# A change to a kernel

A Trainium2 kernel in Tile. Each change is traced through the code before it is run; then its result is given, and at the end why.

## The inputs

From the reference program:

~~~python
D_MODEL = 2048
BATCH = 1
SEQ = 256
DEPTH = 1
A_HEAD_DIM = 128
A_WIDTH = D_MODEL // 2
A_HEADS = A_WIDTH // A_HEAD_DIM
A_CHUNK = 64
B_HEAD_DIM = 128
B_WIDTH = D_MODEL // 2
B_HEADS = B_WIDTH // B_HEAD_DIM
Q_BLOCK = 128
D_FF = -(-(8 * D_MODEL) // (3 * 256)) * 256
N_IN = 4 * A_WIDTH + 3 * B_WIDTH + B_HEADS + 2 * D_MODEL
RMS_EPS = 1e-6
CHUNK = 64
N_META = 16
D_RWKV = 1024
RWKV_HEAD = 64
N_RWKV_HEADS = D_RWKV // RWKV_HEAD
D_DECAY_LORA = 64
D_AAA_LORA = 64
D_CONV = 1024
CONV_GROUP = 64
CONV_WIDTH = 3
LNX_EPS = 64e-5
RW_COLS = 4 * D_RWKV + D_DECAY_LORA + D_AAA_LORA
CV_COLS = 4 * D_CONV
IN_COLS = RW_COLS + CV_COLS
D_MIX = D_RWKV + D_CONV
_drawn_inputs = setup_inputs
def setup_inputs(seed=0):
    out = dict(first_inputs(seed))
    for name, value in second_inputs(seed + 1).items():
        if name != "x":
            out[name + "_2"] = value
    return out
def setup_inputs(seed=0):
    import zlib
    import numpy as np
    out = dict(_drawn_inputs(seed))
    spreads = {}
    factors = {'hgrn_norm_w': 4.455,
     'norm_mix_post': 2.983,
     'norm_ffn_pre': 3.057,
     'norm_ffn_post': 13.102,
     'w_lora_up_2': 5.448,
     'a0_2': 7.629,
     'k_k_2': 200.0,
     'k_a_2': 5.451,
     'lnx_g_2': 19.465,
     'lnx_b_2': 200.0,
     'b_fox_f': 5.033}
    for name, (base, spread) in spreads.items():
        noise = np.random.default_rng([zlib.crc32(name.encode()), seed]).standard_normal(out[name].shape)
        drawn = base * np.exp(spread * noise) if base else spread * noise
        out[name] = __import__('jax').numpy.asarray(drawn.astype(out[name].dtype))
    for name, factor in factors.items():
        out[name] = (out[name] * factor).astype(out[name].dtype)
    return out
~~~

## The kernel

This version passes the check below. Parts that the changes do not touch are left out, as marked.

~~~python
import math
from contextlib import ExitStack
import concourse.bass as bass
import concourse.tile as tile
from concourse import mybir
from concourse._compat import with_exitstack
from concourse.masks import make_identity
F32 = mybir.dt.float32
F32R = mybir.dt.float32r
U8 = mybir.dt.uint8
AF = mybir.ActivationFunctionType
ALU = mybir.AluOpType
AX = mybir.AxisListType
P = 128
D = 2048
S = 256
NM = 16
L = S + NM
KT = D // P
DFF = 5632
NH = 8
RMS_EPS = 1e-6
LNX_EPS = 64e-5
NEG = -1.0e30
WCH = 1024
EMH = math.exp(-0.5)
RATE2 = 1.2
def bc(ap, n):
    return ap.unsqueeze(len(ap.shape)).to_broadcast(list(ap.shape) + [n])
def bc_mid(ap, n):
    s = list(ap.shape)
    return ap.unsqueeze(1).to_broadcast([s[0], n] + s[1:])
# ... lines 33 to 41 left out
):
    nc = tc.nc
    pe, act, dve, pool = nc.tensor, nc.scalar, nc.vector, nc.gpsimd
    PSUM = bass.MemoryType.PSUM
    const = ctx.enter_context(tc.tile_pool(name="const", bufs=1))
    wpool = ctx.enter_context(tc.tile_pool(name="wpool", bufs=4))
    apool = ctx.enter_context(tc.tile_pool(name="apool", bufs=1))
    ps_acc = ctx.enter_context(tc.tile_pool(name="ps_acc", bufs=6, space=PSUM))
    ps_mix = ctx.enter_context(tc.tile_pool(name="ps_mix", bufs=2, space=PSUM))
    dram = ctx.enter_context(tc.tile_pool(name="dram", bufs=1, space=bass.MemoryType.DRAM))
    def acc_bank():
        b = ps_acc.tile([P, 512], F32, name="acc")
        return b
    def mix_bank():
        b = ps_mix.tile([P, 512], F32, name="mx")
        return b
    queue = []
    credit = [0.0]
    def step():
        while queue:
            try:
                return next(queue[0]) or 1.0
            except StopIteration:
                queue.pop(0)
        return 0.0
    def pump(n):
        credit[0] = min(credit[0] + n, n)
        with ExitStack() as es:
            if behind[0] is not None:
                for ins in splits[-1 - behind[0]]:
                    es.enter_context(tc.issue_after(ins.ins))
            while queue and credit[0] > 0.0:
                credit[0] -= step()
    def drain():
        while queue:
            step()
# ... lines 78 to 80 left out
    def split(hi, lo, src):
        return (
            act.copy(hi, src),
            dve.tensor_tensor(lo, src, hi.bitcast(F32), ALU.subtract),
        )
    AHEAD = 3
# ... lines 87 to 93 left out
    def plan_super(w2, c0, ncol, kts, ch=2):
        for k in range(0, len(kts), ch):
            plan.append((w2, kts[k], min(ch, len(kts) - k), c0, ncol))
    def plan_cols(w2, c0, ncol, kts, width=512, ch=2):
        for c in range(c0, c0 + ncol, width):
            plan_super(w2, c, min(width, c0 + ncol - c), kts, ch)
    def load_chunk():
        w2, k0, nk, c0, ncol = plan[pos[0]]
        pos[0] += 1
        st = wpool.tile([P, WCH], F32, name="st", bufs=3)
        n = nk * ncol
        nc.sync.dma_start(
            st[:, :n].rearrange("p (k n) -> p k n", n=ncol),
            w2[k0 * P:(k0 + nk) * P, c0:c0 + ncol].rearrange("(k p) n -> p k n", p=P),
        )
        loaded.append((st[:, :n], ncol))
    def issue_chunk():
# ... lines 111 to 116 left out
        else:
            wh, wl = (wpool.tile([P, WCH], F32R, name=name)[:, :st.shape[1]] for name in ("wh", "wl"))
# ... lines 119 to 123 left out
    def next_chunk(k0, c0, ncol):
        _, pk, nk, pc, pn = plan[pos[1]]
        assert (pk, pc, pn) == (k0, c0, ncol), (plan[pos[1]], k0, c0, ncol)
        pos[1] += 1
        while len(splits) < min(len(plan), pos[1] + AHEAD):
            issue_chunk()
        return nk, ready.pop(0)
# ... lines 131 to 157 left out
    def total(dst, ps):
        act.copy(dst, ps[:, 1, :])
        return dve.tensor_tensor(dst, ps[:, 0, :], dst, ALU.add)
    def scaled(dst, ps, row):
        total(dst, ps)
        dve.tensor_tensor(dst, dst, row, ALU.mult)
# ... lines 164 to 199 left out
    FC = 344
    OUT1_KT = list(range(8, 12)) + list(range(4)) + list(range(12, KT))
    OUT2_KT = list(range(4, 8))
    ALL_KT = list(range(KT))
# ... lines 204 to 224 left out
    ident = const.tile([P, P], F32)
    make_identity(nc, ident)
    ones = const.tile([P, P], F32)
    dve.memset(ones, 1.0)
    eps_t = const.tile([P, 2], F32)
# ... lines 230 to 232 left out
    kpool = ctx.enter_context(tc.tile_pool(name="kpool", bufs=1, side="right"))
    mixers = ExitStack()
    cb1 = mixers.enter_context(tc.tile_pool(name="cb1", bufs=1, side="right"))
    tpool = mixers.enter_context(tc.tile_pool(name="tpool", bufs=1, side="right"))
    def T(i, dt=F32):
        t = tpool.tile([P, 2048], dt, name=f"t{i}")
        return t
    def T8(i, dt=F32):
        return T(i, dt).rearrange("p (k t) -> p k t", t=S)
    def T4(i):
        return T(i, F32R).rearrange("p (k a t) -> p k a t", a=2, t=S)
    scr_stack = ExitStack()
    scr = scr_stack.enter_context(tc.tile_pool(name="scr", bufs=2, side="right"))
    x2d = x[0]
    prow = scr.tile([P, 2, P], F32, name="prow", tag="qe1", bufs=1)
    pcol = const.tile([P, 2, P], F32)
# ... lines 249 to 251 left out
    def add_rows(key, ap, g):
        n = ap.shape[0]
        nc.gpsimd.dma_start(prow[fill[g]:fill[g] + n, g, :], ap)
        rows[key] = (g, fill[g])
        fill[g] += n
    def r128(ap):
        return ap.rearrange("(n p) -> n p", p=P)
    def pv(key, i, n=1):
        g, o = rows[key]
        return pcol[:, g, o + i:o + i + n]
    def param_cols(g):
        b = mix_bank()
        pe.transpose(b[:, :P], prow[:, g, :], ident)
        dve.tensor_copy(pcol[:, g, :], b[:, :P])
    xt = [T(i) for i in (6, 7)]
    def load_x(c0, n):
        for tb in range(2):
            cs = slice(c0, c0 + n)
            nc.sync.dma_start(xt[tb][:, cs], x2d[tb * P:(tb + 1) * P, cs])
    pre_row = scr.tile([16, P], F32, name="pre_row", tag="qe0", bufs=1)
# ... lines 272 to 283 left out
    pre_col = cb1.tile([P, 16], F32)
# ... lines 285 to 287 left out
    def operand(n=S):
        t = apool.tile([P, KT, 2, n], F32R, name="opnd")
        return t
    def split_pair(t, src):
        return split(t[:, :, 0, :], t[:, :, 1, :], src)
    ah = operand()
    def x_pair(kp):
        b = mix_bank()
        for j in range(2):
            for tb in range(2):
                k = 2 * kp + j
                pe.transpose(
                    b[:, j * S + tb * P:j * S + (tb + 1) * P], xt[tb][:, k * P:(k + 1) * P], ident
                )
        bv = b.rearrange("p (k t) -> p k t", t=S)
        h = scr.tile([P, 2, S], F32, name="hq", tag="lg")
        dve.tensor_tensor(h, bv, bc(pre_col[:, 2 * kp:2 * kp + 2], S), ALU.mult)
        hold[:] = split_pair(ah[:, 2 * kp:2 * kp + 2], h)
# ... lines 306 to 310 left out
    def h_ops0(k):
        while x_pairs[0] < min(KT // 2, k // 2 + 3):
            x_pair(x_pairs[0])
            x_pairs[0] += 1
        return h_ops(k)
    def h_ops(k):
        return ah[:, k]
    def h_tok(k, tb):
        return ah[:, k]
    ssq = cb1.tile([P, 2], F32)
    rst = cb1.tile([P, 2], F32)
    rr1 = cb1.tile([P, S], F32, name="rr1")
    dg = cb1.tile([P, S], F32)
    dg_last = [None]
    def inv_norm(dst, src):
        q = act.activation(dst, src, AF.Sqrt, scale=1.0 / D, bias=eps_r)
        dve.reciprocal(dst, dst)
        return q
    def spread(r2):
        dg_last[0] = dve.tensor_tensor(
            dg.rearrange("p (b t) -> p b t", t=P), bc_mid(ident, 2), bc(r2, P), ALU.mult
        )
        b = mix_bank()
        pe.matmul(b[:, :S], ones, dg, start=True, stop=True)
        return b[:, :S]
    def token_sums(b, parts):
        for tb in range(2):
            for i, t in enumerate(parts):
                pe.matmul(
                    b[:, tb:tb + 1], t[:, tb * P:(tb + 1) * P], ones[:, 0:1],
                    start=i == 0, stop=i == len(parts) - 1,
                )
    def row_scales():
        xsq = T(2)
        for tb in range(2):
            act.activation(xsq, xt[tb], AF.Square, accum_out=ssq[:, tb:tb + 1])
            yield
        inv_norm(rst, ssq)
        for _ in range(2):
            yield
        act.copy(rr1, spread(rst))
# ... lines 352 to 355 left out
    bfox = cb1.tile([P, NH], F32)
# ... lines 357 to 365 left out
    cmask = cb1.tile([P, P], F32)
# ... lines 367 to 371 left out
    up_f = const.tile([P, P], F32)
# ... lines 373 to 377 left out
    LEVELS = [16, 8, 4, 2, 1]
    lmask = cb1.tile([P, len(LEVELS), P], U8)
    def block_upper(lev):
        nb = P // lev
        bd = scr.tile([P, P], F32, name="bd", tag="z")
# ... lines 383 to 394 left out
    def level_masks():
        prev = block_upper(32)
        for li, lev in enumerate(LEVELS):
            bd = block_upper(lev)
            mt = scr.tile([P, P], F32, name="mt", tag="pt")
# ... lines 400 to 409 left out
    e127 = cb1.tile([P, P], F32)
    pool.memset(e127, 0.0)
    pool.memset(e127[:, P - 1:P], 1.0)
    lbt = cb1.tile([P, 5, NH], F32)
    omu = const.tile([P, 33], F32)
    oka = const.tile([P, 8], F32)
# ... lines 416 to 431 left out
    def feat_section(c0, evac):
        for s in range(2):
            feat_super(c0 + 512 * s, 512, KT, h_ops0, S, lambda i, ps, s=s: evac(4 * s + i, ps))
# ... lines 435 to 439 left out
    fz = cb1.tile([P, 5, 2, NH], F32)
    def ev_bv(s, tb, ps):
        n = min(FC, 1024 - FC * s)
        act.activation(bv[:, tb, FC * s:FC * s + n], ps[:, :n], AF.Copy, scale=rst[:, tb:tb + 1])
        if n < FC:
            act.activation(fz[:, 0, tb, :], ps[:, n:], AF.Copy, scale=rst[:, tb:tb + 1])
# ... lines 446 to 452 left out
    def pipeline(stages, n):
        for t in range(n + len(stages) - 1):
            for i in reversed(range(len(stages))):
                if 0 <= t - i < n:
                    stages[i](t - i)
                    yield
    exp_last = [None]
    def fox():
# ... lines 461 to 468 left out
        for tb in range(2):
            pe.transpose(b[:NH, tb * P:(tb + 1) * P], fz[:, 4, tb, :], ident)
        fc = scr.tile([NH, 2, S], F32, name="fc", tag="qe0", bufs=1)
        dve.memset(fc[:, 0, :], 1.0)
        dve.tensor_tensor_scan(fc[:, 1, :], fc[:, 0, :], b[:NH, :S], 0.0, ALU.mult, ALU.add)
        fc_dram = dram.tile([NH, S], F32, name="fc_dram")
# ... lines 475 to 479 left out
        def scores(hd):
            b = banks[hd] = mix_bank()
            pe.matmul(b[:, 0:P], bq[:, hd, 0:P], bk[:, hd, 0:P], start=True, stop=True)
            pe.matmul(b[:, P:3 * P], bq[:, hd, P:S], bk[:, hd, :], start=True, stop=True)
        def maxima(hd):
            b = banks.pop(hd)
            lg = lgs[hd] = scr.tile([P, 3 * P], F32, name="lg", tag="lg")
# ... lines 487 to 490 left out
            st8 = sts[hd] = scr.tile([P, 8], F32, name="st8")
# ... lines 492 to 498 left out
        def normalise(hd):
            lg, st8 = lgs[hd], sts.pop(hd)
            dve.reciprocal(st8[:, 6:8], st8[:, 4:6])
            dve.tensor_scalar(lg[:, 0:P], lg[:, 0:P], st8[:, 6:7], None, ALU.mult)
            dve.tensor_scalar(lg[:, P:], lg[:, P:], st8[:, 7:8], None, ALU.mult)
        def turn(hd):
            lg = lgs.pop(hd)
            b = mix_bank()
            for j in range(3):
                pe.transpose(b[:, j * P:(j + 1) * P], lg[:, j * P:(j + 1) * P], ident)
            pt = pts[hd] = scr.tile([P, 3 * P], F32, name="pt", tag="pt")
            act.copy(pt, b[:, :3 * P])
        def values(hd):
            pt = pts.pop(hd)
            b = mix_bank()
            pe.matmul(b[:, :S], bv[:, 0, hd * P:(hd + 1) * P], pt[:, 0:S], start=True, stop=False)
            pe.matmul(b[:, P:S], bv[:, 1, hd * P:(hd + 1) * P], pt[:, S:], start=False, stop=True)
            act.copy(ob[:, hd, :], b[:, :S])
# ... lines 517 to 520 left out
    def ev_af(j, ps):
        sgn = scr.tile([P, S], F32, name="sgn", tag="pt")
        z = scr.tile([P, S], F32, name="z")
        scaled(z, ps, rr1)
        act.activation(ka[:, j, :], z, AF.Sigmoid, scale=-1.0)
        act.activation(sgn, z, AF.Sigmoid)
        pool.tensor_scalar(ka[:, j, :], ka[:, j, :], lbt[:, 4, j:j + 1], None, ALU.mult)
        pool.tensor_scalar(ba[:, j, :], sgn, lbt[:, 4, j:j + 1], lbt[:, 3, j:j + 1], ALU.mult, ALU.add)
    feat_section(1024, ev_af)
    def log_decay():
        for j in range(0, NH, 2):
            with tc.issue_after(exp_last[0].ins):
                act.activation(ba[:, j:j + 2, :], ba[:, j:j + 2, :], AF.Ln)
            yield
            for i in range(4):
                sl = ba[:, j + i // 2, (i % 2) * P:(i % 2 + 1) * P]
                dve.tensor_tensor_scan(sl, ones, sl, 0.0, ALU.mult, ALU.add)
# ... lines 538 to 543 left out
    def hgrn():
        qes = [scr.tile([P, 4, S], F32, name=f"qe{i}", bufs=1) for i in range(2)]
        kes = [scr.tile([P, 4, S], F32, name=f"ke{i}", bufs=1) for i in range(2)]
        sc8 = T(8)
        scs = sc8[:, :1024].rearrange("p (b h n) -> p b h n", b=2, h=4)
        scx = sc8[:, 1024:1536].rearrange("p (h n) -> p h n", h=4)
        for t in qes + kes + [scs]:
            pool.memset(t, 0.0)
        par = 0
        for g in range(2):
            hs = slice(4 * g, 4 * g + 4)
            bsc = None
            for lev in [128, 64, 32] + LEVELS:
                qe, ke = qes[par], kes[par]
                par ^= 1
                def v(t):
                    return t.rearrange("p h (n m) -> p (h n) m", m=2 * lev)
                bb, qq, kk = v(ba[:, hs, :]), v(aq[:, hs, :]), v(ka[:, hs, :])
                q2, k2 = v(qe), v(ke)
                nb = 4 * S // (2 * lev)
                anc = bb[:, :, lev - 1:lev]
                lo = slice(0, lev)
                hi = slice(lev, 2 * lev) if lev == 128 else slice(lev - 1, 2 * lev)
                if lev == 128:
                    act.activation(q2[:, :, hi], bb[:, :, hi], AF.Exp)
                else:
                    pool.tensor_tensor(
                        q2[:, :, hi], bb[:, :, hi], anc.to_broadcast([P, nb, lev + 1]), ALU.subtract
                    )
                    act.activation(q2[:, :, hi], q2[:, :, hi], AF.Exp)
                pool.tensor_tensor(k2[:, :, lo], anc.to_broadcast([P, nb, lev]), bb[:, :, lo], ALU.subtract)
                act.activation(k2[:, :, lo], k2[:, :, lo], AF.Exp)
                dve.tensor_tensor(q2[:, :, hi], q2[:, :, hi], qq[:, :, hi], ALU.mult)
                dve.tensor_tensor(k2[:, :, lo], k2[:, :, lo], kk[:, :, lo], ALU.mult)
                yield
                if lev == 128:
                    b = mix_bank()
                    for h in range(4):
                        pe.matmul(b[:, h * P:(h + 1) * P], ke[:, h, 0:P], qe[:, h, P:S], start=True, stop=True)
                    act.copy(scx, b.rearrange("p (h n) -> p h n", n=P))
                    yield
                    continue
                if lev >= 32:
                    for tb in range(2):
                        b = mix_bank()
                        b4 = b.rearrange("p (h n) -> p h n", n=P)
                        for n0 in range(0, P, 2 * lev):
                            r = slice(n0, n0 + lev)
                            c = slice(n0 + lev - 1, n0 + 2 * lev)
                            for h in range(4):
                                pe.matmul(
                                    b4[r, h, c], ke[:, h, tb * P + n0:tb * P + n0 + lev],
                                    qe[:, h, tb * P + c.start:tb * P + c.stop], start=True, stop=True,
                                )
                            act.copy(scs[r, tb, :, c], b4[r, :, c])
                    yield
                    continue
                li = LEVELS.index(lev)
                for tb in range(2):
                    ts = slice(tb * P, (tb + 1) * P)
                    b = mix_bank()
                    for h in range(4):
                        pe.matmul(b[:, h * P:(h + 1) * P], ke[:, h, ts], qe[:, h, ts], start=True, stop=True)
                    dve.copy_predicated(
                        scs[:, tb], bc_mid(lmask[:, li, :], 4), b.rearrange("p (h n) -> p h n", n=P)
                    )
                yield
            dk = scr.tile([P, 2, 4], F32, name="dk")
            dve.tensor_tensor(
                dk.rearrange("p b h -> p h b"), aq[:, hs, P - 1::P], ka[:, hs, P - 1::P], ALU.mult
            )
            b = mix_bank()
            pe.matmul(b[:, :8], e127, dk.rearrange("p b h -> p (b h)"), start=True, stop=True)
            dve.tensor_tensor(
                scs[:, :, :, P - 1], scs[:, :, :, P - 1], b[:, :8].rearrange("p (b h) -> p b h", h=4), ALU.add
            )
            yield
            for tb in range(2):
                b = mix_bank()
                for h in range(4):
                    o_ = b[:, h * P:(h + 1) * P]
                    hd = 4 * g + h
                    dsl = slice(hd * P, (hd + 1) * P)
                    if tb == 1:
                        pe.matmul(o_, scx[:, h, :], va[:, 0, dsl], start=True, stop=False)
                    pe.matmul(o_, scs[:, tb, h, :], va[:, tb, dsl], start=tb == 0, stop=True)
                st8 = scr.tile([P, 12], F32, name="hst")
                on = scr.tile([P, 4, P], F32, name="on", tag="lg")
                for h in range(4):
                    act.activation(on[:, h, :], b[:, h * P:(h + 1) * P], AF.Square, accum_out=st8[:, h:h + 1])
                hgrn_last[0] = act.activation(st8[:, 4:8], st8[:, 0:4], AF.Sqrt, scale=1.0 / P, bias=eps_r)
                dve.reciprocal(st8[:, 8:12], st8[:, 4:8])
                dve.tensor_tensor(on, b.rearrange("p (h n) -> p h n", n=P), bc(st8[:, 8:12], P), ALU.mult)
                yield
                b2 = mix_bank()
                for h in range(4):
                    pe.transpose(b2[:, h * P:(h + 1) * P], on[:, h, :], ident)
                ts = slice(tb * P, (tb + 1) * P)
                dve.scalar_tensor_tensor(
                    oa[:, hs, ts], b2.rearrange("p (h n) -> p h n", n=P), pv("hnw", 0),
                    ga_s[:, hs, ts], ALU.mult, ALU.mult,
                )
                yield
    queue.append(hgrn())
    for s in range(2):
        tok_super(
            2048 + 512 * s, ALL_KT, h_tok,
            lambda tb, ps, h, s=s: act.activation(
                va[:, tb, 512 * s:512 * s + 512], ps, AF.Copy, scale=rst[:, tb:tb + 1]
            ),
        )
    def ev_ag(j, ps):
        z = scr.tile([P, S], F32, name="z")
        scaled(z, ps, rr1)
        act.activation(ga_s[:, j, :], z, AF.Sigmoid)
        pool.tensor_tensor(ga_s[:, j, :], ga_s[:, j, :], z, ALU.mult)
    feat_section(3072, ev_ag)
    def cols(s, n=512):
        return slice(n * s, n * s + n)
    gb_t = [T(0), T(1)]
    for s in range(4):
        tok_super(
            9224 + 512 * s, ALL_KT, h_tok,
            lambda tb, ps, h, s=s: act.activation(gb_t[tb][:, cols(s)], ps, AF.Copy, scale=rst[:, tb:tb + 1]),
        )
    up = {}
    def pre_b():
        up["b"] = [T4(3), T4(5)]
        for q in range(4):
            ks = slice(2 * q, 2 * q + 2)
            split_pair(up["b"][q // 2][:, 2 * (q % 2):2 * (q % 2) + 2], ob[:, ks, :])
            yield
            g = gb_t[q // 2][:, cols(q % 2, 1024)]
            with tc.issue_after(hgrn_last[0].ins):
                act.activation(g, g, AF.Sigmoid)
            yield
    drain()
    queue.append(pre_b())
    ga_t = [T(2), T(8)]
    def ev_ga(s, tb, ps):
        with tc.issue_after(hgrn_last[0].ins):
            act.activation(ga_t[tb][:, cols(s)], ps, AF.Sigmoid, scale=rst[:, tb:tb + 1])
# ... lines 686 to 688 left out
    def pre_a():
        for q in range(4):
            ks = slice(2 * q, 2 * q + 2)
            split_pair(up["a"][q // 2][:, 2 * (q % 2):2 * (q % 2) + 2], oa[:, ks, :])
            yield
    def up_ops(key):
        return lambda k, tb: up[key][k // 4][:, k % 4]
# ... lines 696 to 698 left out
    def ev_ub(s, tb, ps):
        g = gb_t[tb][:, cols(s)]
        dve.tensor_tensor(g, g, ps, ALU.mult)
# ... lines 702 to 705 left out
    scr = scr_stack.enter_context(tc.tile_pool(name="scr2", bufs=2, side="right"))
    mg = [T4(i) for i in (3, 4, 5, 6)]
    xr = [T(7), T(9)]
    for tb in range(2):
        nc.scalar.dma_start(xr[tb], x2d[tb * P:(tb + 1) * P, :])
    def row_of(vec):
        t = T(10)
        nc.gpsimd.dma_start(t, vec.partition_broadcast(P))
        return t
    wrow = row_of(norm_mix_post[0])
    def turn4(src):
        b = mix_bank()
        for i in range(4):
            pe.transpose(b[:, i * P:(i + 1) * P], src[:, i * P:(i + 1) * P], ident)
        return b.rearrange("p (k t) -> p k t", t=P)
    def tok(tb, c0=0):
        return slice(c0 + tb * P, c0 + tb * P + P)
    def ev_merge(s, tb, ps):
        t = ga_t[tb][:, cols(s)]
        dve.tensor_tensor(t, t, ps, ALU.mult)
        pool.tensor_tensor(t, t, gb_t[tb][:, cols(s)], ALU.add)
        queue.append(turn_merged(s, tb))
    def turn_merged(s, tb):
        b = turn4(ga_t[tb][:, cols(s)])
        split(mg[s][:, :, 0, tok(tb)], mg[s][:, :, 1, tok(tb)], b)
        yield
    for s in range(4):
        tok_super(512 * s, ALL_KT[:8], up_ops("a"), lambda tb, ps, h, s=s: ev_merge(s, tb, ps))
    def norm_join(yw, wrow, gkey, opnd, col0, sxx_in, sxx_out):
        sy = cb1.tile([P, 2, 6], F32, name="sy")
        sq = cb1.tile([P, 2, 8], F32, name="sq")
        rt = cb1.tile([P, 2], F32, name="rt")
        def ev(tb, i, ps):
            j = scr.tile([P, 512], F32, name="junk", bufs=2)
# ... lines 740 to 753 left out
        def products(tb, i):
            j = scr.tile([P, 512], F32, name="junk", bufs=2)
            act.activation(j, yw(tb, i), AF.Square, accum_out=sq[:, tb, i:i + 1])
            j = scr.tile([P, 512], F32, name="junk2", bufs=1)
            dve.scalar_tensor_tensor(
                j, yw(tb, i), 1.0, xr[tb][:, cols(i)], ALU.mult, ALU.mult, accum_out=sq[:, tb, 4 + i:5 + i]
            )
        joined = [0, 0]
        turned = [0, 0]
        def join(tb):
            c = joined[tb]
            joined[tb] += 1
            if c == 3:
                products(tb, 3)
            x_ = xr[tb][:, cols(c)]
            return dve.scalar_tensor_tensor(x_, yw(tb, c), rt[:, tb:tb + 1], x_, ALU.mult, ALU.add)
        def turn(tb):
            c = turned[tb]
            turned[tb] += 1
            if joined[tb] <= c:
                join(tb)
            b = turn4(xr[tb][:, cols(c)])
            for i in range(4):
                k = 4 * c + i
                hi, lo = (opnd[:, k, a, tok(tb, col0)] for a in range(2))
                act.activation(hi, b[:, i, :], AF.Copy, scale=pv(gkey, k))
                dve.scalar_tensor_tensor(lo, b[:, i, :], pv(gkey, k), hi.bitcast(F32), ALU.mult, ALU.subtract)
        def need(k, tb, ahead=2):
            while turned[tb] <= min(3, (k + ahead) // 4):
                turn(tb)
        def sums():
            while min(turned) < 4:
                yield
            tot = scr.tile([P, 2, 2], F32, name="tot", bufs=1)
            dve.tensor_reduce(tot[:, 0, :], sq[:, :, 0:4], AX.X, ALU.add)
            dve.tensor_reduce(tot[:, 1, :], sq[:, :, 4:8], AX.X, ALU.add)
            dve.tensor_tensor(sxx_out, rt, tot[:, 0, :], ALU.mult)
            dve.scalar_tensor_tensor(sxx_out, tot[:, 1, :], 2.0, sxx_out, ALU.mult, ALU.add)
            dve.tensor_tensor(sxx_out, sxx_out, rt, ALU.mult)
            dve.tensor_tensor(sxx_out, sxx_out, sxx_in, ALU.add)
        return ev, join, turn, need, sums
    ssq1 = cb1.tile([P, 2], F32)
    ssq2 = cb1.tile([P, 2], F32)
    rst2 = cb1.tile([P, 2], F32)
    rst3 = cb1.tile([P, 2], F32)
# ... lines 799 to 803 left out
    def ev_o(s, tb, ps):
        ev(tb, s, ps)
        if s == 3:
            for _ in range(2):
                join(tb)
    def early(what, key, ci):
        if what == "tail" and key[0] == 1 and ci == 1:
            turn(0)
        if what == "head" and key[0] == 0 and ci == 1:
            turn(1)
# ... lines 814 to 820 left out
    def scale2():
        yield from sums()
        inv_norm(rst2, ssq1)
        yield
    hid = {}
    def hid_at(k):
        if k // 8 not in hid:
            hid[k // 8] = T8((3, 4, 5, 6, 2, 8)[k // 8])
        return hid[k // 8][:, k % 8]
    def f_ops(k, tb):
        need(k, tb)
        return fo[:, k]
    def turn_hid(s, tb, t):
        b = turn4(t)
        k = 4 * s
        hid_at(k)
        act.copy(hid[k // 8][:, k % 8:k % 8 + 4, tok(tb)], b)
        yield
    for s in range(DFF // 512):
        sg = {}
        def ev_gate(tb, ps, h):
            sg[tb] = scr.tile([P, 512], F32, name="sg")
            act.activation(sg[tb], ps, AF.Silu, scale=rst2[:, tb:tb + 1])
        def ev_hid(tb, ps, h):
            t = scr.tile([P, 512], F32, name="ht")
            dve.scalar_tensor_tensor(t, ps, rst2[:, tb:tb + 1], sg[tb], ALU.mult, ALU.mult)
            queue.append(turn_hid(s, tb, t))
# ... lines 848 to 854 left out
    rr3 = const.tile([P, L], F32)
    mrow = T(0)[:NM, :]
    msc = scr.tile([P, 4, S], F32, name="msc", tag="hh", bufs=3)
# ... lines 858 to 873 left out
    HN = DFF // P // 2
    hq = {}
    hpos = [0]
    def hid_ops(k, tb, s):
        p = HN * s + k // 2
        while hpos[0] < min(2 * HN, p + 2):
            c = hpos[0] % HN
            hq[hpos[0]] = scr.tile([P, 2, 2, S], F32R, name="hh", bufs=3)
            hid_at(2 * c)
            split_pair(hq[hpos[0]], hid[c // 4][:, 2 * (c % 4):2 * (c % 4) + 2, :])
            hpos[0] += 1
        return hq[p][:, k % 2]
# ... lines 886 to 892 left out
    def ev_down(s, tb, ps, h):
        ev(tb, 2 * s + h, ps)
        if s == 1 and h == 1:
            for _ in range(2):
                join(tb)
    def early_down(what, key, ci):
        if key == (1, 1) and ci == 0:
            turn(0)
# ... lines 901 to 905 left out
    def scale3():
        yield from sums()
        inv_norm(rst3, ssq2)
        act.copy(rr3[:, NM:], spread(rst3))
        yield
    def x_ops0(k):
        for tb in range(2):
            need(k, tb)
        return xo[:, k]
    queue.append(scale3())
    def x_ops(t0):
        return lambda k: xo[:, k, :, t0:]
    def ev_shift(dst, mi, ps, t0, z=None):
        n = L - t0
        if z is None:
            z = rw.tile([P, L], F32, name="z", bufs=2)
# ... lines 922 to 931 left out
    def sec(c0, t0, evac):
        feat_super(c0, 512, KT, x_ops(t0), L - t0, evac)
    def k_proj(hf, ops, z):
        kT = kpool.tile([P, 4, L], F32, name="k")
        feat_super(1024 + 512 * hf, 512, KT, ops, L,
                   lambda i, ps: ev_shift(kT[:, i, :], 8 + 4 * hf + i, ps, 0, z()))
        return kT
    x2_dram = dram.tile([2, 2, P, 1024], F32, name="x2tok")
    def keep_residual():
        for hf in range(2):
            for tb in range(2):
                nc.scalar.dma_start(x2_dram[tb, hf], xr[tb][:, 1024 * hf:1024 * hf + 1024])
        yield
    queue.append(keep_residual())
    lt = kpool.tile([P, L], F32, name="lt")
    z_scr = lambda: scr.tile([P, L], F32, name="z", tag="junk", bufs=2)
    def ev_lora(i, ps):
        ev_shift(lt, 32, ps, 0, z_scr())
        act.activation(lt[0:64, :], lt[0:64, :], AF.Tanh)
# ... lines 951 to 956 left out
    mixpool = b2stack.enter_context(tc.tile_pool(name="mixpool", bufs=1, side="right"))
    mixt = mixpool.tile([P, KT, S], F32, name="mixt")
    rwstack = ExitStack()
    rw = rwstack.enter_context(tc.tile_pool(name="rw", bufs=1, side="right"))
    def r4(name, n=L, tag=""):
        t = rw.tile([P, 4, L], F32, name=name, tag=tag or name)
        return t[:, :, :n]
    def conv_half(hf):
        u = rw.tile([P, 4, S + 2], F32, name="u")
        n = S + 2
        def ev_c(i, ps):
            dve.tensor_tensor(u[:, i, :], ps, rr3[:, T14:], ALU.mult)
        def ev_h(i, ps):
            z = rw.tile([P, L], F32, name="z", bufs=2)
            f = 4 * hf + i
            o = mixt[:, 8 + f, :]
            dve.tensor_tensor(z[:, :n], ps, rr3[:, T14:], ALU.mult)
            dve.tensor_tensor(u[:, i, :], u[:, i, :], z[:, :n], ALU.mult)
            act.activation(o, u[:, i, 2:], AF.Copy, scale=pv("conv2", f))
            dve.scalar_tensor_tensor(o, u[:, i, 1:n - 1], pv("conv1", f), o, ALU.mult, ALU.add)
            dve.scalar_tensor_tensor(o, u[:, i, 0:n - 2], pv("conv0", f), o, ALU.mult, ALU.add)
        def ev_g(i, ps):
            z = rw.tile([P, L], F32, name="z", bufs=2)
            g = rw.tile([P, S], F32, name="g", bufs=2)
            o = mixt[:, 8 + 4 * hf + i, :]
            scaled(z[:, :S], ps, rr3[:, NM:])
            act.activation(g, z[:, :S], AF.Sigmoid)
            dve.tensor_tensor(z[:, :S], z[:, :S], o, ALU.mult)
            dve.tensor_tensor(o, z[:, :S], g, ALU.mult)
        def ev_b(i, ps):
            g = rw.tile([P, S], F32, name="g", bufs=2)
            o = mixt[:, 8 + 4 * hf + i, :]
            scaled(g, ps, rr3[:, NM:])
            dve.tensor_tensor(o, o, g, ALU.mult)
# ... lines 991 to 995 left out
    def r_proj(hf):
        rT = r4("r", S)
        sec(512 * hf, T14, lambda i, ps: ev_shift(rT[:, i, :], 4 * hf + i, ps, T14))
        return rT
    def v_proj(hf):
        vf = rw.tile([P, 48 + 4 * L], F32, name="v")
        pool.memset(vf[:, 0:48], 0.0)
        vT = vf[:, 48:].rearrange("p (a t) -> p a t", t=L)
        sec(2048 + 512 * hf, 0, lambda i, ps: ev_shift(vT[:, i, :], 16 + 4 * hf + i, ps, 0))
        return vT, vf
    def g_proj(hf):
        def ev(i, ps):
            g = rw.tile([P, S], F32, name="g", bufs=2)
            f = 4 * hf + i
            ev_shift(mixt[:, f, :], 24 + f, ps, T14)
            act.activation(g, mixt[:, f, :], AF.Sigmoid)
            dve.tensor_tensor(mixt[:, f, :], mixt[:, f, :], g, ALU.mult)
        sec(3072 + 512 * hf, T14, ev)
    def c64(t, pi):
        return t.rearrange("p a (c t) -> p a c t", t=64)[:, :, pi::2, :]
    def rwkv(hf, kT, src):
        f0 = 4 * hf
        ARm = rw.tile([P, 4, 32], F32, name="ARm")
        BKm = rw.tile([P, 4, 64], F32, name="BKm")
        vm = rw.tile([P, 4, 64], F32, name="vm")
        for t in (ARm, BKm, vm):
            pool.memset(t, 0.0)
        sw = r4("sw")
        aa = r4("a")
        for j in range(4):
            f = f0 + j
            b = mix_bank()
            pe.matmul(b[:, :L], wlu[0:64, f * P:(f + 1) * P], lt[0:64, :], start=True, stop=True)
            act.activation(sw[:, j, :], b[:, :L], AF.Sigmoid, bias=wa0[:, f:f + 1])
            b = mix_bank()
            pe.matmul(b[:, :L], wlu[64:P, f * P:(f + 1) * P], lt[64:P, :], start=True, stop=True)
            act.activation(aa[:, j, :], b[:, :L], AF.Sigmoid, bias=wa0[:, 8 + f:9 + f])
            yield 0.7
        kk = r4("kk")
        tmp = r4("tmp")
        for j in range(4):
            act.activation(tmp[:, j, :], kT[:, j, :], AF.Square, scale=pv("k_k", f0 + j))
        for j in range(4):
            dve.tensor_tensor_scan(sw[:, j, :], rmask, sw[:, j, :], 0.0, ALU.mult, ALU.add)
        yield 1.4
        for j in range(4):
            b = mix_bank()
            pe.matmul(b[:, :L], bd64, tmp[:, j, :], start=True, stop=True)
            dve.tensor_scalar(tmp[:, j, :], b[:, :L], 1e-24, None, ALU.max)
        yield 1.6
        act.activation(tmp, tmp, AF.Ln)
        yield 0.6
        act.activation(tmp, tmp, AF.Exp, scale=-0.5)
        yield 0.6
        ein = r4("ein")
        act.activation(ein, sw, AF.Exp, scale=-EMH)
        for j in range(4):
            dve.scalar_tensor_tensor(kk[:, j, :], kT[:, j, :], pv("k_k", f0 + j), tmp[:, j, :], ALU.mult, ALU.mult)
        yield 1.7
        act.activation(sw, sw, AF.Exp, scale=EMH)
        eneg = sw
        for j in range(4):
            f = f0 + j
            dve.tensor_scalar(tmp[:, j, :], aa[:, j, :], pv("k_a", f), oka[:, f:f + 1], ALU.mult, ALU.add)
        dve.tensor_tensor(kT, kT, tmp, ALU.mult)
        yield 0.6
        dve.tensor_tensor(aa, kk, aa, ALU.mult)
        yield 1.3
        AR = rw.tile([P, 2, 4, 2, 2, 64], F32, name="AR")
        BK = rw.tile([P, 2, 4, 2, 2, 64], F32, name="BK")
# ... lines 1066 to 1068 left out
        for pi in range(2):
# ... lines 1070 to 1075 left out
        for pi in range(2):
            dve.tensor_tensor(AR[:, pi, :, :, 1 - pi, :], c64(rT, pi), c64(em, pi), ALU.mult)
        for j in range(4):
            act.activation(tmp[:, j, :S], rT[:, j, :], AF.Copy, scale=pv("r_k", f0 + j))
        yield 1.3
        for pi in range(2):
            dve.tensor_tensor(BK[:, pi, :, :, pi, :], c64(aa[:, :, NM:], pi), c64(nm_, pi), ALU.mult)
            dve.tensor_tensor(BK[:, pi, :, :, 1 - pi, :], c64(kT[:, :, NM:], pi), c64(nm_, pi), ALU.mult)
            if pi == 0:
                dve.tensor_tensor(tmp[:, :, :S], tmp[:, :, :S], kT[:, :, NM:], ALU.mult)
            yield 1.3
        dve.tensor_tensor(BKm[:, :, 0:NM], aa[:, :, :NM], eneg[:, :, :NM], ALU.mult)
        dve.tensor_tensor(BKm[:, :, 32:32 + NM], kT[:, :, :NM], eneg[:, :, :NM], ALU.mult)
        SS = rw.tile([P, 2, 4, 2, 2, P], F32, name="SS")
        SSm = rw.tile([64, 8, 32], F32, name="SSm")
        nd = dram.tile([72, 32, 32], F32, name="nd")
        xd = dram.tile([72, 1024], F32, name="xd")
        for pi in range(2):
            for pp in range(2):
                bs = [mix_bank(), mix_bank()]
                for i in range(4):
                    p, cp = 2 * pp + i // 2, i % 2
                    for h in range(2):
                        q = slice(64 * h, 64 * h + 64)
                        pe.matmul(
                            bs[h][:, i * P:(i + 1) * P],
                            BK[q, pi, p, cp].rearrange("p a t -> p (a t)"),
                            AR[q, pi, p, cp].rearrange("p a t -> p (a t)"),
                            start=True, stop=True,
# ... lines 1105 to 1132 left out
        decs = rw.tile([P, 4, 4], F32, name="decs")
# ... lines 1134 to 1147 left out
        X = r4("X", tag="kk").rearrange("p a t -> p (a t)")[:72, :1024].rearrange("p (s t) -> p s t", t=32)
        XT = r4("XT", tag="tmp").rearrange("p a t -> p (a t)")[:72, :1024].rearrange("p (s t) -> p s t", t=32)
        pool.memset(X, 0.0)
        pool.memset(X.rearrange("p s t -> p (s t)")[:, ::33], 1.0)
        BKt = rw.tile([P, 2, 4, 2, P], F32, name="BKt")
        BKmt = r4("BKmt", P, tag="ein")[:64]
        UV = rw.tile([P, 2, 4, 2, P], F32, name="UV")
        UVm = rw.tile([64, 4, P], F32, name="UVm")
        def turn_values(i):
            b = mix_bank()
            n = P if i < 2 else 64
            for p in range(4):
                pe.transpose(b[0:n, p * P:(p + 1) * P], vf[:, p * L + P * i:p * L + P * i + n], ident)
            bv3 = b.rearrange("p (a t) -> p a t", t=P)
            if i > 0:
                act.copy(UV[0:64, 1, :, i - 1, :], bv3[0:64])
            if i < 2:
                act.copy(UV[64:P, 0, :, i, :], bv3[64:P])
        def turn_meta(src_t, dst, r):
            b = mix_bank()
            for p in range(4):
                pe.transpose(b[0:64, p * P:(p + 1) * P], src_t[:, p, :], ident)
            act.copy(dst[r], b[r, :].rearrange("p (a t) -> p a t", t=P))
        def turn_keys(pi, hp):
            b = mix_bank()
            for i in range(4):
                p, cp = 2 * hp + i // 2, i % 2
                pe.transpose(b[:, i * P:(i + 1) * P], BK[:, pi, p, cp].rearrange("p a t -> p (a t)"), ident)
            act.copy(
                BKt[:, pi, 2 * hp:2 * hp + 2].rearrange("p a c t -> p (a c) t"),
                b.rearrange("p (a t) -> p a t", t=P),
            )
        turns = [lambda i=i: turn_values(i) for i in range(3)]
        turns += [lambda: turn_meta(vm, UVm, slice(32, 64)), lambda: turn_meta(BKm, BKmt, slice(0, 64))]
        turns += [lambda pi=pi, hp=hp: turn_keys(pi, hp) for pi in range(2) for hp in range(2)]
        turns.pop(0)()
# ... lines 1184 to 1198 left out
        TT = rw.tile([P, 16, 64], F32, name="TT", tag="v")
        TTm = rw.tile([32, 8, 32], F32, name="TTm")
        DD = r4("DD", tag="a").rearrange("p a t -> p (a t)")[:, :1024].rearrange("p (s t) -> p s t", t=64)
        pool.memset(TT, 0.0)
        yield 1.1
        nc.scalar.dma_start(xd, X.rearrange("p s t -> p (s t)"))
        while turns:
            turns.pop(0)()
        src["turned"] = True
        yield 1.1
        yield 1.1
# ... lines 1210 to 1212 left out
        for pi in range(2):
            for g in range(2):
                r0 = 64 * pi + 32 * g
                blk = 16 * (2 * pi + g)
                nc.scalar.dma_start(TT[r0:r0 + 32, :, 32 * g:32 * g + 32], xdv[:, blk:blk + 16, :])
        yield 1.1
        yield 1.1
        yield 1.1
        Z = r4("Z", P, tag="kk")
        Zd = r4("Zd", P, tag="tmp")
        pool.memset(Z, 0.0)
        Rm = rw.tile([32, 512], F32, name="Rm", tag="s2", bufs=2)
        b = mix_bank()
        for i in range(8):
            p, h = i // 2, i % 2
            pe.matmul(
                b[0:32, i * 64:(i + 1) * 64], SSm[32:64, i, :], UVm[32:64, p, 64 * h:64 * h + 64],
                start=True, stop=True,
            )
        act.activation(Rm, b[0:32, :], AF.Copy, scale=-1.0)
        yield
        yield
        dve.transpose(DD.rearrange("p a t -> p (a t)"), TT.rearrange("p a t -> p (a t)"))
        b = mix_bank()
        for i in range(8):
            pe.matmul(
                b[0:32, i * 64:(i + 1) * 64], TTm[:, i, :], Rm[:, i * 64:(i + 1) * 64], start=True, stop=True
            )
        act.copy(UVm[0:32].rearrange("p a t -> p (a t)"), b[0:32, :])
        yield
        QQ = rw.tile([P, 512], F32, name="QQ", tag="s2", bufs=2)
        b = mix_bank()
        for pi in range(2):
            a = 64 * pi
            for i in range(16):
                p, cp, h = i // 4, (i // 2) % 2, i % 2
                pe.matmul(
                    b[a + 32:a + 64, i * 32:(i + 1) * 32],
                    SS[a:a + 32, pi, p, cp, h, a + 32:a + 64], DD[a:a + 32, i, 0:32],
                    start=True, stop=True,
                )
            act.copy(QQ[a + 32:a + 64, :], b[a + 32:a + 64, :])
        yield
        b = mix_bank()
        for i in range(8):
            p, h = i // 2, i % 2
            q = slice(64 * h, 64 * h + 64)
            pe.matmul(
                b[q, p * P + 64 * h:p * P + 64 * h + 64], BKmt[:, p, q], UVm[:, p, q], start=True, stop=True
            )
        for h in range(2):
            q = slice(64 * h, 64 * h + 64)
            act.copy(Z[q, :, q], b[q, :].rearrange("p (a t) -> p a t", t=P)[:, :, q])
        yield
        b = mix_bank()
        for pi in range(2):
            a = 64 * pi
            for i in range(16):
                pe.matmul(
                    b[a:a + 32, i * 32:(i + 1) * 32],
                    QQ[a + 32:a + 64, i * 32:(i + 1) * 32], TT[a + 32:a + 64, i, 32:64],
                    start=True, stop=True,
                )
            act.activation(
                TT[a:a + 32, :, 32:64], b[a:a + 32, :].rearrange("p (i t) -> p i t", t=32), AF.Copy, scale=-1.0
            )
        yield
        Y = r4("Y", tag="a").rearrange("p a t -> p (a t)")[:, :1024].rearrange("p (c a t) -> p c a t", c=2, t=P)
        def group_norm(cp):
            yv = Y[:, cp].rearrange("p a (h t) -> p (a h) t", t=64)
            ls = rw.tile([P, 3, 8], F32, name="ls")
            yq = r4("yq", tag="sw").rearrange("p a t -> p (a t)")[:, :512].rearrange("p (g t) -> p g t", t=64)
            dve.tensor_reduce(ls[:, 0, :], yv, AX.X, ALU.add)
            dve.tensor_scalar(ls[:, 0, :], ls[:, 0, :], 1.0 / 64, None, ALU.mult)
            dve.tensor_tensor(yv, yv, bc(ls[:, 0, :], 64), ALU.subtract)
            act.activation(yq, yv, AF.Square)
            yield
            dve.tensor_reduce(ls[:, 1, :], yq, AX.X, ALU.add)
            act.activation(ls[:, 2, :], ls[:, 1, :], AF.Sqrt, scale=1.0 / 64, bias=eps_t[:, 1:2])
            dve.reciprocal(ls[:, 2, :], ls[:, 2, :])
            dve.tensor_tensor(yv, yv, bc(ls[:, 2, :], 64), ALU.mult)
# ... lines 1294 to 1296 left out
            for p in range(4):
                pe.transpose(b[:, p * P:(p + 1) * P], Y[:, cp, p, :], swap)
            yn = r4("yn", P, tag="ein")
            for p in range(4):
                f = f0 + p
                act.activation(
                    yn[:, p, :], b[:, p * P:(p + 1) * P], AF.Identity, scale=pv("lnx_g", f), bias=pv("lnx_b", f)
                )
            yield
            ts = slice(cp * P, (cp + 1) * P)
            dve.tensor_tensor(yn, yn, bon[:, :, ts], ALU.add)
            mo = mixt[:, f0:f0 + 4, ts]
            dve.tensor_tensor(mo, mo, yn, ALU.mult)
            yield
        norm0 = group_norm(0)
        for c in range(4):
            cp, pi = c // 2, c % 2
            a, o = 64 * pi, 64 * (1 - pi)
            ra, ro = slice(a, a + 64), slice(o, o + 64)
            b = mix_bank()
            b3 = b.rearrange("p (a t) -> p a t", t=P)
            for p in range(4):
                pe.matmul(b3[:, p, :], AR[:, pi, p, cp].rearrange("p a t -> p (a t)"), Z[:, p, :], start=p == 0, stop=False)
            for p in range(4):
                for h in range(2):
                    e = slice(64 * h, 64 * h + 64)
                    pe.matmul(
                        b3[ra, p, e], SS[ro, pi, p, cp, h, a:a + 64], UV[ro, pi, p, cp, e],
                        start=False, stop=p == 3 and h == 1,
                    )
            R = rw.tile([P, 4, P], F32, name="R", tag="s2", bufs=2)
            act.activation(R[ra], b3[ra], AF.Copy, scale=-1.0)
            if c < 3:
                for h in range(2):
                    q = slice(64 * h, 64 * h + 64)
                    dve.tensor_tensor(Zd[q, :, q], Z[q, :, q], bc(decs[q, :, c], 64), ALU.mult)
            if c >= 2:
# ... lines 1334 to 1337 left out
            for p in range(4):
                for h in range(2):
                    e = slice(64 * h, 64 * h + 64)
                    pe.matmul(b23[ra, p, e], TT[ra, 4 * p + 2 * cp + h, :], R[ra, p, e], start=True, stop=True)
            act.copy(UV[ra, pi, :, cp, :], b23[ra])
            if c >= 2:
                next(norm0)
# ... lines 1345 to 1366 left out
    prow2 = rw.tile([16, P], F32, name="prow2")
# ... lines 1368 to 1371 left out
    wa0 = rw.tile([P, 16], F32, name="wa0")
    dve.tensor_copy(wa0, b[:, :16])
    rmask = rw.tile([P, L], F32, name="rmask")
# ... lines 1375 to 1377 left out
    bd64 = rw.tile([P, P], F32, name="bd64")
# ... lines 1379 to 1381 left out
    swap = rw.tile([P, P], F32, name="swap")
    dve.tensor_copy(swap[:, 0:64], ident[:, 64:P])
    dve.tensor_copy(swap[:, 64:P], ident[:, 0:64])
    mk = rw.tile([P, 2, P], F32, name="mk")
    for h in range(2):
        q = slice(64 * h, 64 * h + 64)
        for pi in range(2):
# ... lines 1389 to 1391 left out
    mkm = rw.tile([64, 32], F32, name="mkm")
# ... lines 1393 to 1395 left out
    wlu = rw.tile([P, 1024], F32, name="wlu")
# ... lines 1397 to 1416 left out
    x0 = [rw.tile([P, 2, 2, S], F32R, name="x0", tag="wlu"), rw.tile([P, 4, 2, S], F32R, name="x1", tag="BK")]
# ... lines 1418 to 1421 left out
    def mix_ops(k):
        if k not in OUT1_KT:
            return mo[:, k]
        i = OUT1_KT.index(k)
        while done[0] < min(12, i // 2 * 2 + 6):
            j = OUT1_KT[done[0]]
            split_pair(mo[:, j:j + 2], mixt[:, j:j + 2, :])
            done[0] += 2
        return mo[:, k] if i >= N0 else x0[0][:, i] if i < 2 else x0[1][:, i - 2]
    xt2 = [mixt[:, 8:12, :], mixt[:, 12:16, :], mixt[:, 0:4, :], rw.tile([P, 4, S], F32, name="x3", tag="u")]
    def x_cols(tb, s):
        return xt2[2 * tb + s // 2][:, 2 * (s % 2):2 * (s % 2) + 2, :].rearrange("p a t -> p (a t)")
    def ev_part(s, tb, ps):
        if s == 0 and tb == 0:
            for i in range(4):
                nc.scalar.dma_start(xt2[i].rearrange("p a t -> p (a t)"), x2_dram[i // 2, i % 2])
        dve.tensor_tensor(x_cols(tb, s), x_cols(tb, s), ps, ALU.add)
# ... lines 1439 to 1443 left out
    gfr = rw.tile([P, D], F32, name="gfr", tag="AR")
    nc.gpsimd.dma_start(gfr, norm_f_g.partition_broadcast(P))
    fs = rw.tile([P, 2, 8], F32, name="fs")
    def ev_out(s, tb, ps):
        xs = x_cols(tb, s)
        dve.tensor_tensor(xs, xs, ps, ALU.add)
        sqj = rw.tile([P, 512], F32, name="sqj", tag="s2", bufs=2)
        act.activation(sqj, xs, AF.Square, accum_out=fs[:, tb, s:s + 1])
        if s < 2 + tb:
            pool.tensor_tensor(xs, xs, gfr[:, 512 * s:512 * s + 512], ALU.mult)
# ... lines 1454 to 1474 left out
    for tb in range(2):
# ... lines 1476 to 1489 left out
_INS = [
# ... lines 1491 to 1496 left out
_OUT_SHAPE = (1, S, D)
def kernel(**inputs):
# ... lines 1499 to 1503 left out
    for name in _INS:
        a = _np.ascontiguousarray(inputs[name])
        arrays[f"in_{name}_dram"] = a
        args.append(
            nc.dram_tensor(f"in_{name}_dram", a.shape, mybir.dt.from_np(a.dtype), kind="ExternalInput").ap()
        )
    args.append(nc.dram_tensor("out_0_dram", _OUT_SHAPE, F32, kind="ExternalOutput").ap())
# ... lines 1511 to 1515 left out
~~~

## The check

Each version is built for the chip and then run in the instruction-level simulator with its race detector on. The run must end, and the outputs must be finite and agree with the reference within bounds. A version can fail by a data race, a semaphore race, a deadlock, NaN or inf, wrong values, a read of memory that it has not written, or a refusal by the build. The simulator fills memory that was never written with NaN and refuses most reads of bytes that still belong to an earlier tile. Tile gives a tile its slot at its first write; tiles of one tag take their slots in the order in which the code first writes them, while other ready work may be reordered; a deadlock over slots is found when the kernel is built.

## Change 1, to the kernel above

~~~diff
--- before.py
+++ after.py
@@ -602,11 +602,23 @@
                 for tb in range(2):
                     ts = slice(tb * P, (tb + 1) * P)
                     b = mix_bank()
+                    b4 = b.rearrange("p (h n) -> p h n", n=P)
+                    def asking(t):
+                        return t.rearrange("p (n m) -> p n m", m=2 * lev)[:, :, lev - 1:]
                     for h in range(4):
-                        pe.matmul(b[:, h * P:(h + 1) * P], ke[:, h, ts], qe[:, h, ts], start=True, stop=True)
-                    dve.copy_predicated(
-                        scs[:, tb], bc_mid(lmask[:, li, :], 4), b.rearrange("p (h n) -> p h n", n=P)
-                    )
+                        for i in range(0, P, 64):
+                            ks = slice(tb * P + i, tb * P + i + 64)
+                            pe.matmul(
+                                asking(b4[i:i + 64, h, i:i + 64]), ke[:, h, ks], asking(qe[:, h, ks]),
+                                start=True, stop=True,
+                            )
+                    def all_asking(t):
+                        return t.rearrange("p h (n m) -> p h n m", m=2 * lev)[:, :, :, lev - 1:]
+                    for i in range(0, P, 64):
+                        r = slice(i, i + 64)
+                        dve.copy_predicated(
+                            all_asking(scs[r, tb, :, r]), bc_mid(asking(lmask[r, li, r]), 4), all_asking(b4[r, :, r])
+                        )
                 yield
             dk = scr.tile([P, 2, 4], F32, name="dk")
             dve.tensor_tensor(
@@ -1024,12 +1036,12 @@
         aa = r4("a")
         for j in range(4):
             f = f0 + j
-            b = mix_bank()
-            pe.matmul(b[:, :L], wlu[0:64, f * P:(f + 1) * P], lt[0:64, :], start=True, stop=True)
-            act.activation(sw[:, j, :], b[:, :L], AF.Sigmoid, bias=wa0[:, f:f + 1])
-            b = mix_bank()
-            pe.matmul(b[:, :L], wlu[64:P, f * P:(f + 1) * P], lt[64:P, :], start=True, stop=True)
-            act.activation(aa[:, j, :], b[:, :L], AF.Sigmoid, bias=wa0[:, 8 + f:9 + f])
+            bs = [mix_bank(), mix_bank()]
+            for i in range(2):
+                r = slice(64 * i, 64 * i + 64)
+                pe.matmul(bs[i][:, :L], wlu[r, f * P:(f + 1) * P], lt[r, :], start=True, stop=True)
+            act.activation(sw[:, j, :], bs[0][:, :L], AF.Sigmoid, bias=wa0[:, f:f + 1])
+            act.activation(aa[:, j, :], bs[1][:, :L], AF.Sigmoid, bias=wa0[:, 8 + f:9 + f])
             yield 0.7
         kk = r4("kk")
         tmp = r4("tmp")
@@ -1241,17 +1253,19 @@
         act.copy(UVm[0:32].rearrange("p a t -> p (a t)"), b[0:32, :])
         yield
         QQ = rw.tile([P, 512], F32, name="QQ", tag="s2", bufs=2)
-        b = mix_bank()
-        for pi in range(2):
-            a = 64 * pi
-            for i in range(16):
-                p, cp, h = i // 4, (i // 2) % 2, i % 2
+        bs = [mix_bank(), mix_bank()]
+        for i in range(16):
+            p, cp, h = i // 4, (i // 2) % 2, i % 2
+            for pi in range(2):
+                a = 64 * pi
                 pe.matmul(
-                    b[a + 32:a + 64, i * 32:(i + 1) * 32],
+                    bs[pi][a + 32:a + 64, i * 32:(i + 1) * 32],
                     SS[a:a + 32, pi, p, cp, h, a + 32:a + 64], DD[a:a + 32, i, 0:32],
                     start=True, stop=True,
                 )
-            act.copy(QQ[a + 32:a + 64, :], b[a + 32:a + 64, :])
+        for pi in range(2):
+            r = slice(64 * pi + 32, 64 * pi + 64)
+            act.copy(QQ[r, :], bs[pi][r, :])
         yield
         b = mix_bank()
         for i in range(8):
@@ -1264,17 +1278,19 @@
             q = slice(64 * h, 64 * h + 64)
             act.copy(Z[q, :, q], b[q, :].rearrange("p (a t) -> p a t", t=P)[:, :, q])
         yield
-        b = mix_bank()
-        for pi in range(2):
-            a = 64 * pi
-            for i in range(16):
+        bs = [mix_bank(), mix_bank()]
+        for i in range(16):
+            for pi in range(2):
+                a = 64 * pi
                 pe.matmul(
-                    b[a:a + 32, i * 32:(i + 1) * 32],
+                    bs[pi][a:a + 32, i * 32:(i + 1) * 32],
                     QQ[a + 32:a + 64, i * 32:(i + 1) * 32], TT[a + 32:a + 64, i, 32:64],
                     start=True, stop=True,
                 )
+        for pi in range(2):
+            r = slice(64 * pi, 64 * pi + 32)
             act.activation(
-                TT[a:a + 32, :, 32:64], b[a:a + 32, :].rearrange("p (i t) -> p i t", t=32), AF.Copy, scale=-1.0
+                TT[r, :, 32:64], bs[pi][r, :].rearrange("p (i t) -> p i t", t=32), AF.Copy, scale=-1.0
             )
         yield
         Y = r4("Y", tag="a").rearrange("p a t -> p (a t)")[:, :1024].rearrange("p (c a t) -> p c a t", c=2, t=P)
~~~

### Trace

1. The hunks.
- Hunk 1 (`hgrn`, levels 16, 8, 4, 2, 1): four 128×128 matmuls become eight matmuls of 64 output partitions with strided `asking` output and moving operand. One `copy_predicated` becomes two on 64 partitions with 4-D views. It touches a `ps_mix` tile (tag `mx`, 2 slots), `ke`, `qe`, `scs`, `lmask`.
- Hunk 2 (`rwkv` LoRA): two `mx` tiles are taken together, both matmuls come first, then both sigmoids.
- Hunk 3 (`QQ`): one bank becomes two, one per `pi`, with matmuls interleaved over `pi`.
- Hunk 4 (`TT` upper block): the same reshaping.

2. Hunk 1, shapes. `asking` of a [64, 64] view gives [64, 64/(2·lev), lev+1].
- lev=16: 2 blocks × 17 = 34 columns, 15..31 and 47..63.
- lev=4: 8 × 5 = 40 columns.
- lev=1: 32 × 2 = 64 columns, all of them.

The moving operand `asking(qe[:, h, ks])` is [128, n, lev+1] and the output `asking(b4[i:i + 64, h, i:i + 64])` is [64, n, lev+1], so the column counts agree. The stationary `ke[:, h, ks]` is [128, 64], giving 64 output partitions. For tb=1, i=64, h=3: `ks` = 192..255, output partitions 64..127, bank columns 3·128+64 = 448 up to 511, inside one 2 KiB bank.

3. Do two TensorE tiles collide in the bank? Both operands start at partition 0 with K=128, so there is one row tile, and outputs at 0 and 64 are different column tiles. The Trainium skill, "PSUM — Partial Sum Buffer", states that column tiles may share a bank on disjoint partitions, while row tiles may not. The same page warns that a `start=True` matmul clears the written-bits of the bank on its quadrants but leaves the data. Every matmul here is `start=True, stop=True`, so nothing accumulates and the earlier heads' columns stay intact for the reader.

4. Does the predicated copy read PSUM that was not written? It reads `all_asking(b4[r, :, r])`: partitions r, heads 0..3, columns r, blocks of 2·lev from offset lev−1. For r = 0..63 those are the i=0 outputs of all four heads, and for r = 64..127 the i=64 outputs. Since i is a multiple of 2·lev ≤ 32, the block grids coincide. The read set equals the written set exactly.

5. Legality of the predicated copy. The output `scs[r, tb, :, r]` is [64, 4, 64], viewed as [64, 4, n, lev+1]: steps 128, 2·lev, 1. The mask `bc_mid(asking(lmask[r, li, r]), 4)` is [64, 4, n, lev+1] with step 0 on heads. The data view has the same shape. The Trainium skill, "SBUF — State Buffer", describes an operand as a start address with step/count pairs in a 4-D layout, so three free dims fit. Mask and output both start at partition 0, or both at 64. The only PSUM input is the data. Whether the builder limits `copy_predicated` to fewer free dims, the Trainium skill does not say; this remains an open risk, not a finding.

6. Values: are any elements dropped that the old copy wrote? The new code skips (a) row and column in different 64-halves, and (b) columns at block offsets 0..lev−2. This is harmless if `lmask[:, li, :]` is zero there. The bodies of `block_upper` and `level_masks` are partly left out. The printed lines give: `prev = block_upper(32)`, then `bd = block_upper(lev)` with `nb = P // lev`, so each level is built from blocks of size 2·lev ≤ 32 and lev. The data side bounds it further:
- `q2[:, :, hi]` with `hi = slice(lev - 1, 2 * lev)` is the only part of `qe` this level computes. Offsets 0..lev−2 hold zeros or values from another level with another anchor.
- `anc = bb[:, :, lev - 1:lev]` is per block of 2·lev, so a product of a key and a query from different blocks mixes two anchors and is not a valid score.

The only valid products lie within one 2·lev block with query offset ≥ lev−1, all inside the new view. Skipped places keep the `pool.memset(t, 0.0)` value or what an earlier level wrote, as a zero mask also left them. Column P−1 has offset 2·lev−1 and is covered, ahead of the `dk` addition.

7. Hunk 2, slots. `ps_mix` has `bufs=2`. For j=0, `bs[0]` and `bs[1]` each need a slot at their matmul. Can either wait on a tile whose last reader comes later? Each printed `mx` user before this point has its reader (copy or activation) written before its `yield`. For j=1, `bs[0]` needs a slot freed by j=0's sigmoids, which read only what j=0's matmuls wrote and `wa0`. The same holds up to j=3, and no `yield` falls between allocation and readers, so no cycle forms. The matmuls are different row tiles (`r` = 0..63 and 64..127), and each writes its own live tile, hence its own bank. L = 272 ≤ 512. `sw` takes rows 0:64 with bias `f`, and `aa` takes rows 64:128 with bias `8 + f`, as before.

8. Hunk 3. For pi=0 the operands sit at partitions 0..31 and the output at 32..63 of `bs[0]`. For pi=1 they sit at 64..95 and 96..127 of `bs[1]`. Columns: i=0 writes 0..31, i=15 writes 480..511, so all 512 columns are written. The interleaved row tiles 0 and 64 go to separate banks. `act.copy(QQ[r, :], bs[pi][r, :])` with r = 32..63 and 96..127 reads just those partitions. The previous `mx` tile is read by `act.copy(UVm[0:32]...)` before the `yield`, so both slots can free. `QQ` (tag `s2`, 2 slots) shares with `Rm` only, and its first write is still the pi=0 copy.

9. Hunk 4. Operands are `QQ[a + 32:a + 64, ...]` and `TT[a + 32:a + 64, i, 32:64]`, written by step 8's copies and by the `xdv` DMAs with g=1 (r0 = 32, 96). Outputs are at 0..31 of `bs[0]` and 64..95 of `bs[1]`. The activations write `TT[0:32, :, 32:64]` and `TT[64:96, :, 32:64]`, disjoint from the partitions the matmuls read, so moving the pi=0 write later changes no input. The intervening `Z` bank is read by its two copies before its `yield`. No semaphores are written by hand; Tile derives the waits from these accesses.

10. Weighing. No fault is certain. Hunks 2 to 4 keep values and give each row tile its own bank. The riskiest new access is the PSUM read `all_asking(b4[r, :, r])`, closed by the matmul output `asking(b4[i:i + 64, h, i:i + 64])` covering the same elements. Residual risks are a build refusal of the 4-D predicated copy or strided matmul output, then a mask wider than step 6 implies. The version is expected to pass.

Verdict before the run: it passes the check (chance of passing: 77 in 100).

### Result

The version passed the check. It also gave the right result on a Trainium2 chip.

## Why change 1 passed

A near version read memory that it had not written, or went out of bounds:

~~~text
RuntimeError: Attempt to read data for psum tensor mx_3105 (id: 89) accessed memory that's potentially conflicting with
  - mx_374 (line 56, id: 14)
  - mx_2525 (line 56, id: 68)
  - mx_2762 (line 56, 
~~~

From that version to this one:

~~~diff
--- before.py
+++ after.py
@@ -613,8 +613,10 @@
                                 start=True, stop=True,
                             )
+                    def all_asking(t):
+                        return t.rearrange("p h (n m) -> p h n m", m=2 * lev)[:, :, :, lev - 1:]
                     for i in range(0, P, 64):
                         r = slice(i, i + 64)
                         dve.copy_predicated(
-                            scs[r, tb, :, r], bc_mid(lmask[r, li, r], 4), b4[r, :, r]
+                            all_asking(scs[r, tb, :, r]), bc_mid(asking(lmask[r, li, r]), 4), all_asking(b4[r, :, r])
                         )
                 yield
~~~

The weak spot is the predicated copy out of the `mx` tile in `hgrn`. The new matmuls write only `asking(b4[i:i + 64, h, i:i + 64])`: block offsets lev−1 and up, so 34 of 64 columns per head at lev=16, 36 at lev=8, 40 at lev=4, 48 at lev=2, all 64 at lev=1. The old full-tile matmul wrote every column, which protected the old full read.

The deciding rule is the check's, and the message shows it: most reads of bytes still belonging to an earlier tile are refused. The run also shows that a zero in `lmask` does not excuse such a read.

`all_asking(b4[r, :, r])` cuts the data operand to exactly the written columns, with output and mask cut alike. The near version read `b4[r, :, r]` whole: at lev=16, columns 0..14 and 32..46 of each 64-wide piece, 30 per head, which this tile never wrote. The message reports a read of `mx_3105` conflicting with earlier `mx` tiles (`mx_374`, `mx_2525`, `mx_2762`); it names no instruction, so this copy is the likely reader, being the only code that differs.

The near version on a chip: not run. The mask would likely discard those columns, since the narrowed version gives right values.

The trace in hindsight. The forecast was right. Step 4 decided it: the read set of `all_asking(b4[r, :, r])` matches the matmul outputs, and step 10 named it the riskiest access. Two side claims in the trace are false, though neither changes the verdict. Step 7 says that each printed `mx` user has its reader written before its `yield`, but in `fox` the bank that `scores` takes is read in `maxima`, a separate stage, and `pipeline` yields after each stage. Step 8 says that `QQ` shares tag `s2` with `Rm` only, but `R` in the later chunk loop and `sqj` in `ev_out` carry that tag too.

Step 6 rested partly on left-out lines of `block_upper` and `level_masks`, inferring the mask's extent from the anchors; step 7 could look only at the printed `mx` users. The result settles the open doubts: the build accepted the 4-D `copy_predicated` (step 5) and the strided matmul output (step 10), no needed element was dropped (step 6), and the paired `mix_bank()` calls formed no slot cycle (steps 7 to 9). The chip run also gave the right result.

To carry over. When a matmul's PSUM output is narrowed to a strided subset of a recycled tile, compare every reader's access pattern with the written columns element by element; the simulator refuses a predicated copy's read of unwritten columns even where the mask would discard them.
